# A change to a kernel

A Trainium2 kernel in raw Bass. Each change is traced through the code before it is run; then its result is given, and at the end why.

## The inputs

From the reference program:

~~~python
D_MODEL = 1024
BATCH = 1
SEQ = 512
DEPTH = 2
D_MIX = D_MODEL
W_CONV = D_MIX // 4
W_GLA = D_MIX // 4
W_MLA = D_MIX // 4
W_CFM = D_MIX // 4
SC_WIDTH = 3
GLA_HEADS = 4
GLA_DV = W_GLA // GLA_HEADS
GLA_DK = GLA_DV // 2
GLA_LOWRANK = 16
GLA_TAU = 16.0
GLA_CHUNK = 64
MLA_HEADS = 4
MLA_V_DIM = W_MLA // MLA_HEADS
MLA_NOPE = 64
MLA_ROPE = 32
MLA_Q_RANK = 256
MLA_KV_RANK = 128
ROPE_BASE = 10000.0
Q_BLOCK = 128
CFM_WIDTH = 31
D_FF = 2816
FFN_CONV_WIDTH = 3
DN_ALPHA = (2.0 * DEPTH) ** 0.25
DN_BETA = (8.0 * DEPTH) ** -0.25
EPS = 1e-5
SPLIT_SIZES = (
    W_CONV, W_CONV, W_CONV,
    GLA_HEADS * GLA_DK, GLA_HEADS * GLA_DK, W_GLA, W_GLA,
    GLA_LOWRANK, GLA_LOWRANK,
    MLA_Q_RANK, MLA_KV_RANK, MLA_ROPE,
    2 * W_CFM,
)
D_IN = sum(SPLIT_SIZES)
DEPTH_2 = 1
CTX_LEN = 256
GRID_W = 64
MIX_W = 2 * D_MODEL
SSD_HEADDIM = 64
SSD_W = 3 * MIX_W // 4
SSD_HEADS = SSD_W // SSD_HEADDIM
SSD_GROUPS = 4
SSD_HPG = SSD_HEADS // SSD_GROUPS
SSD_STATE = 128
def setup_inputs(seed=0):
    out = dict(first_inputs(seed))
    for name, value in second_inputs(seed + 1).items():
        if name != "x":
            out[name + "_2"] = value
    return out
def setup_inputs(seed=0):
    import zlib
    import numpy as np
    out = dict(_drawn_inputs(seed))
    spreads = {}
    factors = {'b_gla_a': 8.0,
     'g_gla_head': 6.704,
     'g_mla_q': 6.305,
     'g_mla_kv': 4.272,
     'g_cfm_ln': 5.17,
     'b_cfm_ln': 4.92,
     'g_branch': 3.417,
     'ctx_2': 7.158,
     'c_ctx_2': 8.0,
     'b_mod_2': 2.88,
     'norm1_w_2': 5.312,
     'norm2_w_2': 3.384,
     'conv_b_2': 21.996,
     'd_skip_2': 35.232,
     'ssd_norm_w_2': 6.205,
     'pool_scale_2': 2.799,
     'router_b_2': 6.975,
     'b1_2': 24.877,
     'b2_2': 64.0,
     'final_norm_w_2': 8.148}
    for name, (base, spread) in spreads.items():
        noise = np.random.default_rng([zlib.crc32(name.encode()), seed]).standard_normal(out[name].shape)
        drawn = base * np.exp(spread * noise) if base else spread * noise
        out[name] = jnp.asarray(drawn.astype(out[name].dtype))
    for name, factor in factors.items():
        out[name] = (out[name] * factor).astype(out[name].dtype)
    return out
~~~

## The kernel

This version passes the check below. Parts that the changes do not touch are left out, as marked.

~~~python
from contextlib import ExitStack
import numpy as np
import concourse.bass as bass
from concourse import mybir
P = 128
T = 512
TB = T // P
D = 1024
KD = D // P
DEPTH = 2
D_FF = 2816
KF = D_FF // P
# ... lines 13 to 21 left out
FFN_TAPS = 3
GLA_TAU = 16.0
GRID_W = 64
GRID_ROWS = T // GRID_W
POOL_WINDOWS = (2, 4, 8, 16)
POOL_PAD = max(POOL_WINDOWS) // 2
# ... lines 28 to 35 left out
GW = HPG * HEAD_W
XC = SSD_W // P
SSD_TAPS = 5
DT_W = 2 * SSD_HEADS
EXPERTS = 32
# ... lines 41 to 46 stand in the diff
SWIGLU_ALPHA = 1.702
SWIGLU_LIMIT = 7.0
MAX_BLOCKS = T * TOP_K // P + EXPERTS
ALPHA = (2.0 * DEPTH) ** 0.25
EPS = 1e-5
EPS2 = 1e-6
RING = 8
TILE = 1024
# ... lines 55 to 72 left out
def offsets(spec, start=0):
    out, at = {}, start
# ... lines 75 to 87 left out
class Count:
    def __init__(self, key, found, prefix=()):
        self.key, self.found, self.prefix, self.n = key, found, prefix, 0
    def note(self, *name):
        self.found[self.prefix + name] = (self.key, self.n)
    def up(self, *names):
        self.n += 1
        for name in names:
            self.note(*name)
        return 1
# ... lines 98 to 101 left out
def build(nc, io, marks, found):
    with ExitStack() as ctx:
# ... lines 104 to 107 left out
        pe_done, act_done, dve_done = sem("pe_done"), sem("act_done"), sem("dve_done")
# ... lines 109 to 124 left out
        s_ctx = sem("context_loaded")
        s_used = sem("weight_tile_used")
        s_tile = [sem(f"weight_slot{r}_loaded") for r in range(RING)]
# ... lines 128 to 133 left out
        ring = sb("ring", [P, RING, TILE])
        hT = sb("hT", [P, KD, T])
        x_at = -(-nc.sbuf_base // 32) * 32
        xT = sb("xT", [P, KD, T])
        sq = sb("sq", [P, KD, T])
        rows_sb = sb("rows", [P, NROWS])
# ... lines 140 to 148 left out
        work_at = -(-nc.sbuf_base // 32) * 32
# ... lines 150 to 153 left out
        def col(l, name, i=0):
            a = COMMON_AT[name][0] if l is None else at_ + l * LAYER_N + LAYER_AT[name][0]
            return cols[:, a + i:a + i + 1]
# ... lines 157 to 161 left out
            return rows_sb[:, a:a + n]
        place = [0]
        def region(n):
            place[0] += n
            assert place[0] <= WORK, place
# ... lines 167 to 172 stand in the diff
        kc = rows(HEADS)
        qc = rows(HEADS)
        vmla = rows(TB, MIX)
        score = rows(2)
        probs = rows(2)
        probs_t = region(2 * TB * T).rearrange("p (r s t) -> p r s t", s=TB, t=T)
        negmax, rsum = region(16), region(16)
        turned = rows(2)
        place[0] = mixer_start
        cpos = rows(2)
        khat = region(4 * P).rearrange("p (d r s) -> p d r s", d=2, r=2)
        qhat = region(4 * T).rearrange("p (d r t) -> p d r t", d=2, r=2)
        qdiag = region(2 * HEADS * T).rearrange("p (d j n) -> p d j n", d=2, j=TB)
        kdec = region(2 * NSUB * P).rearrange("p (d i s) -> p d i s", d=2, i=NSUB)
        amat23 = region(2 * TB * T).rearrange("p (h j t) -> p h j t", h=2, j=TB)
        amat01 = sq[:].rearrange("p (h j) t -> p h j t", h=2)
        spare = lambda name: proj[:, SLOT[name]:SLOT[name] + 2, :]
# ... lines 190 to 199 stand in the diff
        btok = rows(TB, GROUPS * P)
        y_start = place[0]
        xctx = rows(CB, SSD_W)
        bctx = rows(CB, GROUPS * P)
        place[0] = y_start
        ytok = rows(TB, SSD_W)
        states = rows(2, SSD_W)
        xw, xs = region(SSD_W), region(SSD_W)
        seg_at = place[0]
        seg_in = rows(2, HPG * P)
# ... lines 210 to 227 left out
        pooled = xs[:, 0:2 * T].rearrange("p (r t) -> p r t", t=T)
        def squares(width):
            if width == T:
                return sq[:]
            return sq[:, 0:KD * width // T, :].rearrange("p k t -> p (k t)").rearrange("p (k t) -> p k t", t=width)
# ... lines 233 to 241 stand in the diff
        sel = parts("sel", 1, P)[:, 0, :]
        picks = parts("picks", TB * EXPERTS, 4)[:].rearrange("p (b e) c -> p b e c", e=EXPERTS)
        picks_e = parts("picks_e", TB, 4)
        biases = parts("biases", 1, 3 * D)[:, 0, :]
        w_parts = [nc.alloc_sbuf_tensor_at(f"w_part{i}", [P, TILE], F32R, offset=x_at + 4 * i * TILE)[:] for i in range(8)]
        w_parts += [parts(f"w_part{8 + i}", 1, TILE)[:, 0, :] for i in range(2 * SPLITS - 8)]
        w_hi, w_lo = w_parts[0::2], w_parts[1::2]
        h2 = rows(TB, D)
        raw_at = place[0]
        block_rows = region(D)
# ... lines 252 to 277 left out
        def when(*name):
            return marks[name][1] if marks is not None else 1
# ... lines 280 to 290 left out
        def bank_of(*name):
            return banks[marks[("bank",) + name][1] if marks is not None else 0]
        @block.sync
        def _(sp):
            sp.dma_start(consts[:], io["consts"]).then_inc(s_in, 16)
            sp.dma_start(cols[:], io["cols"]).then_inc(s_in, 16)
            sp.dma_start(xT[:], io["x"].rearrange("p (k t) -> p k t", t=T)).then_inc(s_in, 16)
            sp.dma_start(pos_i[64:96, :], io["positions"].to_broadcast([32, T])).then_inc(s_in, 16)
            sp.dma_start(rows_sb[:], io["rows"].to_broadcast([P, NROWS])).then_inc(s_in, 16)
# ... lines 300 to 304 left out
            for n in range(n_tiles):
                if n >= RING:
                    sp.wait_ge(s_used, n + 1 - RING)
                sp.dma_start(ring[:, n % RING, :], io["wstream"][tile_at(n)]).then_inc(s_tile[n % RING], 16)
            def load(e, t, signal, count):
# ... lines 310 to 315 left out
                sp.dma_start(ring[:, t % RING, :], src).then_inc(s_tile[t % RING], 16)
# ... lines 317 to 329 left out
            last = blocks_but_last(sp)
            with sp.Fori(0, last) as i:
                loads(i, sp.value_load(table[0:1, 0, bass.ds(i + 1, 1)], min_val=0, max_val=EXPERTS - 1))
            loads(last, None)
            sp.wait_ge(s_put, last * 16 + 32)
            for b in range(TB):
                sp.dma_start(h2[:, b, :], y_rows[b * P:(b + 1) * P, :]).then_inc(s_sum, 16)
            sp.wait_ge(dve_done, when("normed", ("final",), KD - 1))
            sp.dma_start(io["out"].rearrange("p (k t) -> p k t", t=T), xT[:]).then_inc(s_out, 16)
            sp.wait_ge(s_out, 16)
        @block.gpsimd
        def _(pool):
            pool.wait_ge(dve_done, when("zeros"))
# ... lines 343 to 349 stand in the diff
            for half in range(2):
                for at, name, n in ((0, "b1", 2 * D), (2 * D, "b2", D)):
                    pool.dma_start(biases_raw[half * 32:half * 32 + 32, at:at + n], io[name]).then_inc(s_bias, 16)
            did = Count("pool", found)
            nc.gpsimd.iota(slot_row, pattern=[[P, TB]], base=T, channel_multiplier=1,
# ... lines 355 to 431 left out
            last = blocks_but_last(pool)
# ... lines 433 to 436 left out
        def _(pe):
            did = Count("pe", found)
            state = {"job": 0, "tile": 0, "pending": 0, "stream": 0, "mod": 0}
            holder = [None] * 8
            def bank(*name):
                b = state["job"] % 8
                state["job"] += 1
                if holder[b] is not None:
                    pe.wait_ge(*reached("free", *holder[b]))
                holder[b] = name
                found[("bank",) + name] = ("bank", b)
                return banks[b]
            def mm(out, l, r, start, stop, *full):
                ins = nc.tensor.matmul(out, l, r, start=start, stop=stop)
                if full:
                    ins.then_inc(pe_done, did.up(("full",) + full))
                elif state["pending"]:
                    ins.then_inc(s_used, state["pending"])
                    state["pending"] = 0
            def loaded(index):
                n = state["tile"]
                state["tile"] += 1
                found[("tile", n)] = ("tile", index)
                pe.wait_ge(s_tile[n % RING], 16 * (n // RING + 1))
                return ring[:, n % RING, :]
            def tile():
                if state["stream"] == MOD_AT:
                    state["stream"] += 6 * KD
                state["stream"] += 1
                return loaded(state["stream"] - 1)
            def modulation(part):
                out = bank("mod", part)
                first, n = MOD_PARTS[part]
# ... lines 470 to 478 left out
            def used(n=1):
                state["pending"] += n
# ... lines 481 to 486 left out
            def norm(tag, src, at, n, ones, center=True, width=T):
# ... lines 488 to 492 left out
                chunks(("var", tag), lambda k: ones, lambda k: squares(width)[:, at + k, :], n, width=width,
                       ready=("square", tag))
                if ("var", tag) in MOD_PARTS:
                    modulation(("var", tag))
            def running(kind, tag, src, k, ready):
                if k == 0:
                    state[kind] = bank(kind, tag)
                pe.wait_ge(*reached(*ready, k))
                mm(state[kind][:], ones_d, src[:, k, :], k == 0, k == KD - 1, *((kind, tag) if k == KD - 1 else ()))
            def project(name, ready=None):
                w = tile().rearrange("p (k m) -> p k m", m=P)
                chunks(name, lambda k: w[:, k, :], lambda k: hT[:, k, :], KD, ready=ready)
                used()
# ... lines 506 to 508 left out
            for l in range(DEPTH):
# ... lines 510 to 534 left out
                pe.wait_ge(dve_done, when("normed", ("kv", l), 0))
# ... lines 536 to 540 left out
                pe.wait_ge(dve_done, when("normed", ("q", l), 1))
# ... lines 542 to 604 left out
                for b in range(4):
                    pe.wait_ge(dve_done, when("normed", ("branch", l, b), 1))
                for m in range(KD):
                    w = tile().rearrange("p (k m) -> p k m", m=P)
                    chunks(("mix", l, m), lambda k: w[:, k, :], lambda k: yn[:, k, :], KD)
                    used()
                    if m > 0:
# ... lines 612 to 633 stand in the diff
            norm(("ctx1",), None, 0, KD, ones_d, center=False, width=CTX)
            norm(("x1",), None, 0, KD, ones_d, center=False)
            for k in range(KD):
                pe.wait_ge(act_done, when("norm_out", ("ctx1",), k))
                pe.wait_ge(act_done, when("norm_out", ("x1",), k))
            def turn(c):
                for kind, n, src in (("x", TB, conv_x[:, c % 2] if c < XC else b_t[:, c - XC]),
                                     ("c", CB, conv_c[:, c % 2])):
                    pe.wait_ge(act_done, when("conv_out", kind, c))
                    out = bank("tok", kind, c)
                    for b in range(n):
                        ins = nc.tensor.transpose(out[:, b * P:(b + 1) * P], src[:, b * P:(b + 1) * P], ident)
                    ins.then_inc(pe_done, did.up(("full", "tok", kind, c)))
# ... lines 647 to 671 left out
            for s, (d, kind, b) in enumerate(SCAN):
                if kind == "x":
# ... lines 674 to 691 left out
                    for g in range(GROUPS):
                        if g == 0:
                            pe.wait_ge(dve_done, when("state", SCAN_PREV[s]))
# ... lines 695 to 766 left out
            while state["stream"] < n_tiles:
# ... lines 768 to 795 left out
            def expert_block(i, more):
                turn_did = Count("pe", found, ("moe" if more else "moe_last",))
                def bias(out, at):
# ... lines 799 to 802 left out
                def product(t, left_hi, left_lo, out, k):
                    pe.wait_ge(s_lo, i * MOE_TILES + (t + 1))
                    hi, lo = w_hi[t % SPLITS], w_lo[t % SPLITS]
# ... lines 806 to 848 left out
            last = blocks_but_last(pe)
# ... lines 850 to 861 left out
        def _(act):
# ... lines 863 to 895 left out
            for l in range(DEPTH):
# ... lines 897 to 930 left out
                for b in range(TB):
                    act.wait_ge(pe_done, when("full", "mv", l, b))
                    act.wait_ge(act_done, did.n)
                    nc.scalar.activation(vmla[:, b, :], bank_of("mv", l, b)[:, 0:MIX], ACT.Copy).then_inc(act_done,
                        did.up(("free", "mv", l, b), ("mv_kept", l, b)))
                scale = (NOPE + ROPE) ** -0.5
                def turned_out(i):
# ... lines 938 to 940 left out
                    nc.scalar.activation(probs_t[:, h % 2, :, b * P:(b + 1) * P], bank_of("turn", l,
                        i)[:].rearrange("p (s t) -> p s t", t=P), ACT.Copy).then_inc(act_done, did.up(("free",
                        "turn", l, i), ("turned", l, i)))
                    if b == TB - 1:
# ... lines 945 to 947 left out
                        nc.scalar.activation(y[o:o + DV, 4 + h // 2, :], bank_of("yc", l, h)[o:o + DV, :],
                            ACT.Copy).then_inc(act_done, did.up(("free", "yc", l, h), ("yc", l, h)))
# ... lines 950 to 978 left out
                for j in range(TB):
                    for d in range(2):
                        if j > 0:
                            act.wait_ge(pe_done, when("full", "gdiag", l, j - 1, d))
                        for i in range(NSUB):
# ... lines 984 to 986 left out
                            nc.scalar.activation(kdec[:, d, i, s0:s1], cpos[:, d, j * P + s0:j * P + s1], ACT.Exp,
                                bias=cpos[:, d, a:a + 1], scale=-1.0).then_inc(act_done, did.up(*([("kdec_exp", l, j,
                                d)] if i == NSUB - 1 else [])))
                    for d in range(2):
                        if 0 < (TB - 1 - j, j)[d]:
# ... lines 992 to 996 left out
                            nc.scalar.activation(khat[:, d, j % 2, :], cpos[:, d, j * P:(j + 1) * P], ACT.Exp,
                                bias=cpos[:, d, a:a + 1], scale=-1.0).then_inc(act_done, did.up())
# ... lines 999 to 1001 left out
                    for h in range(HEADS):
                        act.wait_ge(pe_done, when("full", "goff", l, j, h))
                        src = bank_of("goff", l, j, h)
                        if j > 0:
                            act.wait_ge(act_done, did.n)
                            nc.scalar.activation(amat(h)[:, j, 0:j * P], src[:, 0:j * P],
                                ACT.Copy).then_inc(act_done, did.up(*([("free", "goff", l, j,
                                h)] if j == TB - 1 else [])))
                        if j < TB - 1:
                            act.wait_ge(act_done, did.n)
                            nc.scalar.activation(amat(h)[:, j, (j + 1) * P:T], src[:, (j + 1) * P:T],
                                ACT.Copy).then_inc(act_done, did.up(("free", "goff", l, j, h)))
                did.note("amat_off", l)
                for h in range(HEADS):
# ... lines 1016 to 1019 left out
                    nc.scalar.activation(proj[o:o + DV, SLOT["b0"] + h // 2, :], src[o:o + DV, :],
                        ACT.Copy).then_inc(act_done, did.up(("free", "yb", l, h)))
# ... lines 1022 to 1029 left out
                shifted(("cfm", l), proj, y[:, 6:8, :], 2, lambda k: col(l, "cfm_b", k), ACT.Silu)
                for b, ready in enumerate((("ya", l), ("yb_gated", l), None, None)):
                    if ready:
                        act.wait_ge(dve_done, when(*ready))
                    else:
                        act.wait_ge(act_done, did.n)
                    for k in range(2):
                        act.wait_ge(act_done, did.n)
                        nc.scalar.activation(sq[:, 2 * b + k, :], y[:, 2 * b + k, :], ACT.Square).then_inc(act_done,
                            did.up(("square", ("branch", l, b), k)))
# ... lines 1040 to 1045 stand in the diff
                    if c >= 2:
                        act.wait_ge(dve_done, when("act_ff", l, c - 2))
                    act.wait_ge(act_done, did.n)
# ... lines 1049 to 1066 stand in the diff
            for tag, src, width in ((("ctx1",), hc, CTX), (("x1",), hT, T)):
                if width == T:
                    act.wait_ge(pe_done, when("full", "var", ("ctx1",)))
                for k in range(KD):
                    act.wait_ge(act_done, did.n)
# ... lines 1072 to 1075 left out
            shifted(("x1",), xT, xT, KD, lambda k: modv[:, k, 0:1])
            def convolved(c):
# ... lines 1078 to 1080 left out
                nc.scalar.activation(dst, conv_x[:, c % 2], ACT.Silu, bias=col2("conv_b", c)).then_inc(act_done,
# ... lines 1082 to 1087 left out
            def to_tokens(c):
                for kind, n, xd, bd in (("x", TB, xtok, btok), ("c", CB, xctx, bctx)):
                    dst, o = (xd, c * P) if c < XC else (bd, (c - XC) * P)
                    act.wait_ge(pe_done, when("full", "tok", kind, c))
                    act.wait_ge(act_done, did.n)
                    nc.scalar.activation(dst[:, :, o:o + P], bank_of("tok", kind, c)[:,
                        0:n * P].rearrange("p (b m) -> p b m", m=P), ACT.Copy).then_inc(act_done, did.up(("free",
                        "tok", kind, c), ("tokens", kind, c)))
            act.wait_ge(dve_done, when("pads2"))
            for c in range(XC + 2 * GROUPS):
                for kind, pad, width in (("x", pad_x, T), ("c", pad_c, CTX)):
                    if kind == "c" and c >= XC + GROUPS:
                        continue
                    if c >= 2:
                        act.wait_ge(dve_done, when("conv", kind, c - 2))
                    act.wait_ge(pe_done, when("full", "chan", kind, c))
                    act.wait_ge(act_done, did.n)
                    nc.scalar.activation(pad[:, c % 2, 2:width + 2], bank_of("chan", kind, c)[:, 0:width],
                        ACT.Copy).then_inc(act_done, did.up(("free", "chan", kind, c), ("chan_kept", kind, c)))
# ... lines 1107 to 1115 left out
            nc.scalar.activation(dt[:], dt[:], ACT.Ln, bias=const("ones")[:, 0:1]).then_inc(act_done,
# ... lines 1117 to 1125 left out
            nc.scalar.activation(flat(cs), bank_of("cs")[:, 0:NB * DT_W], ACT.Copy).then_inc(act_done,
# ... lines 1127 to 1147 left out
            for cg in range(SSD_W // 512):
                for b in range(TB):
                    i = cg * TB + b
                    if i >= 2:
                        act.wait_ge(dve_done, when("gated", i - 2))
# ... lines 1153 to 1158 left out
            for b in range(TB):
                act.wait_ge(dve_done, when("gated", (SSD_W // 512 - 1) * TB + b))
# ... lines 1161 to 1167 left out
            for g in range(4):
# ... lines 1169 to 1172 left out
                nc.scalar.activation(pool_in[:, g % 2, :, POOL_PAD:POOL_PAD + GRID_W], bank_of("pool",
                    g)[:].rearrange("p (r t) -> p r t", t=GRID_W), ACT.Copy).then_inc(act_done, did.up(("free",
# ... lines 1175 to 1263 left out
            last = blocks_but_last(act)
# ... lines 1265 to 1273 left out
        def _(dve):
            did = Count("dve", found)
            norms = []
            def modulated(part):
                first, n = MOD_PARTS[part]
# ... lines 1279 to 1290 left out
            def centre(tag, src, n):
                dve.wait_ge(pe_done, when("full", "mean", tag))
                mean = bank_of("mean", tag)
# ... lines 1294 to 1363 left out
            for l in range(DEPTH):
# ... lines 1365 to 1410 left out
                    nc.vector.tensor_copy(qc[0:NOPE, h, :], src[0:NOPE, :]).then_inc(dve_done, did.up(("free", "qh",
                        l, h)))
# ... lines 1413 to 1443 left out
                for d in range(2):
                    dve.wait_ge(act_done, when("la_log", l, d))
                    dve.wait_ge(dve_done, did.n)
                    nc.vector.scalar_tensor_tensor(out=z_la[:, d, :], in0=z_la[:, d, :], scalar=0.0, in1=e_la[:, d,
                        :], op0=ALU.min, op1=ALU.subtract).then_inc(dve_done, did.up())
# ... lines 1449 to 1461 left out
                for d in range(2):
# ... lines 1463 to 1468 left out
                    nc.vector.tensor_tensor(z_la[:, d, :].rearrange("p (n s) -> p n s", s=SUB), pos, anchor,
                        ALU.subtract).then_inc(dve_done, did.up(("qdiag_arg", l)))
# ... lines 1471 to 1528 left out
                dve.wait_ge(act_done, when("norm_out", ("cfm", l), 1))
                for b in range(4):
                    scaled(("branch", l, b), yn[:, 2 * b:2 * b + 2, :], y[:, 2 * b:2 * b + 2, :], 2,
                           lambda k: col(l, "branch_g", 2 * b + k))
                for m in range(KD):
                    dve.wait_ge(pe_done, when("full", "mix", l, m))
                    dve.wait_ge(dve_done, did.n)
                    nc.vector.scalar_tensor_tensor(out=xT[:, m, :], in0=hT[:, m, :], scalar=ALPHA, in1=bank_of("mix",
                        l, m)[:], op0=ALU.mult, op1=ALU.add).then_inc(dve_done, did.up(("free", "mix", l, m),
                        ("norm_in", ("ln1", l), m)))
                dve.wait_ge(dve_done, did.n)
                centre(("ln1", l), xT, KD)
                scaled(("ln1", l), xT, xT, KD, lambda k: col(l, "ln1_g", k))
# ... lines 1542 to 1578 stand in the diff
            for i, (section, which, name) in enumerate(((1, 1, "norm1_w"), (1, 0, "norm1_w"), (4, 0, "norm2_w"))):
                dve.wait_ge(dve_done, did.n)
                nc.vector.scalar_tensor_tensor(out=gains[:, i, :], in0=modv[:, section * KD:(section + 1) * KD,
                    which], scalar=1.0, in1=col2(name, 0, KD), op0=ALU.add, op1=ALU.mult).then_inc(dve_done,
                    did.up())
            def rms_scaled(tag, dst, src, gain, width=T):
                inv = inverse(tag, width)
                for k in range(KD):
                    nc.vector.scalar_tensor_tensor(out=dst[:, k, :], in0=src[:, k, :], scalar=gain(k), in1=inv,
                        op0=ALU.mult, op1=ALU.mult).then_inc(dve_done, did.up(("normed", tag, k), *([("normed_all",
# ... lines 1589 to 1602 left out
            def convolve(c):
                kinds = [("x", pad_x, conv_x, T), ("c", pad_c, conv_c, CTX)][:2 if c < XC + GROUPS else 1]
                for kind, pad, dst, width in kinds:
                    dve.wait_ge(act_done, when("chan_kept", kind, c))
# ... lines 1607 to 1637 left out
            nc.vector.tensor_tensor(flat(wdec), bank_of("total")[:, 0:NB * DT_W], flat(cs),
                ALU.subtract).then_inc(dve_done, did.up(("wdec_arg",)))
            dve.wait_ge(act_done, when("wdec_exp"))
            dve.wait_ge(dve_done, did.n)
            nc.vector.tensor_tensor(wdec[:], wdec[:], dt[:], ALU.mult).then_inc(dve_done, did.up(("free", "total")))
# ... lines 1643 to 1646 left out
            for s, (d, kind, b) in enumerate(SCAN):
# ... lines 1648 to 1713 left out
                first = s < 2
# ... lines 1715 to 1724 left out
                        nc.vector.tensor_copy(st, src).then_inc(dve_done, did.up(("free", "st", s, g), ("state", s)))
                    else:
                        dve.wait_ge(dve_done, did.n)
                        nc.vector.tensor_tensor(st, st, src, ALU.add).then_inc(dve_done, did.up(("free", "st", s, g),
                            ("state", s)))
# ... lines 1730 to 1738 left out
                    nc.vector.tensor_tensor(v, v, zs[:, i % 2, :], ALU.mult).then_inc(dve_done, did.up(("gated", i)))
# ... lines 1740 to 1745 left out
            for g, window in enumerate(POOL_WINDOWS):
# ... lines 1747 to 1751 left out
                lo, hi = POOL_PAD - window // 2 + 1, POOL_PAD + GRID_W + window // 2 - 1
# ... lines 1753 to 1756 left out
                while 2 * half < window:
                    lo, hi = lo + half, hi - half
# ... lines 1759 to 1865 left out
            nc.vector.tensor_tensor(table_f[r, 1, :], number, table_f[r, 1, :], ALU.subtract).then_inc(dve_done,
# ... lines 1867 to 1884 left out
            def rest_of_tile(i, t):
                dve.wait_ge(s_hi, i * MOE_TILES + (t + 1))
                nc.vector.tensor_tensor(w_lo[t % SPLITS], ring[:, t % RING, :], w_hi[t % SPLITS].bitcast(F32),
                                        ALU.subtract).then_inc(s_lo, 1)
            for t in range(SPLITS):
                dve.wait_ge(s_hi, t + 1)
                nc.vector.tensor_tensor(w_lo[t % SPLITS], ring[:, t % RING, :], w_hi[t % SPLITS].bitcast(F32),
                                        ALU.subtract).then_inc(s_lo, 1)
            for half in range(2):
                c = slice(4 * half, 4 * half + 4)
                dve.wait_ge(act_done, when("first_xg_hi", half))
                nc.vector.tensor_tensor(xg_lo[:, c, :], by_slot((6, 0)[half]), xg_hi[:, c, :].bitcast(F32),
                    ALU.subtract).then_inc(dve_done, did.up(("first_xg_kept",)))
            def expert_block(i, more):
# ... lines 1899 to 1913 left out
                def rest_of_act(half):
                    c = slice(4 * half, 4 * half + 4)
                    dve.wait_ge(moe_act_done, in_turn(i, "act_hi", half, more=more))
                    nc.vector.tensor_tensor(act_lo[:, c, :], by_slot(6 + half), act_hi[:, c, :].bitcast(F32),
                        ALU.subtract).then_inc(moe_dve_done, turn_did.up(("act_lo", half)))
# ... lines 1919 to 1930 left out
                if more:
                    for half in range(2):
                        c = slice(4 * half, 4 * half + 4)
                        dve.wait_ge(moe_act_done, in_turn(i, "xg_hi", half, more=more))
                        nc.vector.tensor_tensor(xg_lo[:, c, :], by_slot((6, 0)[half]), xg_hi[:, c, :].bitcast(F32),
                            ALU.subtract).then_inc(moe_dve_done, turn_did.up(("xg_kept", half)))
# ... lines 1937 to 1940 left out
            last = blocks_but_last(dve)
            with dve.Fori(0, last) as i:
                expert_block(i, True)
            expert_block(last, False)
            for m in range(KD):
                dve.wait_ge(pe_done, when("full", "sums", m))
                nc.vector.scalar_tensor_tensor(out=hT[:, m, :], in0=bank_of("sums", m), scalar=modv[:, 5 * KD + m, 0:1],
                    in1=hT[:, m, :], op0=ALU.mult, op1=ALU.add).then_inc(dve_done, did.up(("summed", m),
                    ("free", "sums", m)))
# ... lines 1950 to 1955 stand in the diff
        spots += [(("kv", l), 1)]
        spots += [(("gla", l, j), n) for j, n in enumerate((10, 1, 1, 1))]
        spots += [(("yb", l), 2), (("cfm", l), 2), (("var", ("branch", l, 3)), 4)]
        spots += [(("var", (name, l)), 1) for name in ("ln1", "ln2")]
    first = 0
    for part, n in spots:
        MOD_PARTS[part] = (first, n)
        first += n
    assert first == 6 * KD, first
# ... lines 1965 to 1989 left out
    full = -(-k // 8) * 8
# ... lines 1991 to 1995 left out
def layer_tiles(inp, l):
    w = inp["w_in"][l]
    zeros = lambda n: np.zeros((D, n), w.dtype)
    cut, at = {}, 0
# ... lines 2000 to 2013 left out
    up = np.zeros((P, 512), w.dtype)
# ... lines 2015 to 2046 left out
def layout(inputs):
# ... lines 2048 to 2058 left out
    rows = [inp["dt_bias_2"], inp["a_log_2"], inp["d_skip_2"], inp["router_b_2"]]
# ... lines 2060 to 2069 left out
def kernel(**inputs):
# ... lines 2071 to 2073 left out
    def program(marks):
# ... lines 2075 to 2078 left out
        found = {}
# ... lines 2080 to 2085 left out
~~~

## The check

Each version is built for the chip and then run in the instruction-level simulator with its race detector on. The run must end, and the outputs must be finite and agree with the reference within bounds. A version can fail by a data race, a semaphore race, a deadlock, NaN or inf, wrong values, a read of memory that it has not written, or a refusal by the build. The simulator fills memory that was never written with NaN and refuses most reads of bytes that still belong to an earlier tile. The race detector takes semaphore waits and drains, with what follows from them, as order. Queue order serves between TensorE's matmuls and transposes, except in the row-tile case below; on another engine it does not order a compute instruction's write after an earlier compute instruction's read, whatever the distance. It also counts as data races, when nothing orders them, two engines on one PSUM bank and 32-partition quadrant, reads included; two matmuls from different row tiles of one tiling mode into one bank and quadrant; and two Pool instructions in which different Q7 cores both read or both write the same 16 partitions, the cores being counted from each operand's start partition. A wait on an engine's compute instruction covers its earlier compute instructions. Most reads of SBUF or PSUM bytes last written under another tensor's name are refused, padding included.

## Change 1, to the kernel above

~~~diff
--- before.py
+++ after.py
@@ -41,6 +41,8 @@
 TOP_K = 4
 SPLITS = 6
 MOE_TILES = 3 * KD
+NSPLIT = 3
+ACT_SLOTS = 9
 ROWS_X = 2 * T
 NO_LOGIT = -3e38
 PICKED = 3e38
@@ -167,6 +169,9 @@
             return work[:, place[0] - n:place[0]]
         def rows(n, t=T):
             return region(n * t).rearrange("p (c t) -> p c t", t=t)
+        def parts(name, n, t):
+            region(n * t)
+            return nc.alloc_sbuf_tensor_at(name, [P, n, t], F32R, offset=work_at + 4 * (place[0] - n * t))
         proj = rows(len(PROJ))
         vtok = rows(TB, MIX)
         mixer_start = place[0]
@@ -190,10 +195,15 @@
         z_la, cneg, e_la, dtmp = spare("c0"), spare("h0"), spare("cq0"), spare("gate0")
         yn = proj[:, 0:KD, :]
         place[0] = 0
-        act_ff = rows(KF)
+        act_hi_ff, act_lo_ff = parts("act_hi_ff", ACT_SLOTS, T), parts("act_lo_ff", ACT_SLOTS, T)
         ubuf = rows(4, T + 2)
         cbuf = rows(4)
         gbuf = rows(2)
+        h_hi, h_lo = parts("h_hi", KD, T), parts("h_lo", KD, T)
+        split_parts = [parts(f"split_part{i}", 1, TILE)[:, 0, :] for i in range(2)]
+        split_parts += [nc.alloc_sbuf_tensor_at(f"split_part{2 + i}", [P, TILE], F32R,
+                                                offset=x_at + 4 * (KD * T + i * TILE))[:] for i in range(4)]
+        split_hi, split_lo = split_parts[0::2], split_parts[1::2]
         y = xT
         place[0] = 0
         xtok = rows(TB, SSD_W)
@@ -233,9 +243,6 @@
         def amat(h):
             return (amat01 if h < 2 else amat23)[:, h % 2]
         place[0] = 0
-        def parts(name, n, t):
-            region(n * t)
-            return nc.alloc_sbuf_tensor_at(name, [P, n, t], F32R, offset=work_at + 4 * (place[0] - n * t))
         xg_hi, xg_lo = parts("xg_hi", KD, P), parts("xg_lo", KD, P)
         act_hi, act_lo = parts("act_hi", KD, P), parts("act_lo", KD, P)
         pick = parts("pick", TB, P)
@@ -343,7 +350,7 @@
             pool.dma_start(y_rows.rearrange("(g p) d -> p g d", p=P),
                            padc[:].rearrange("p a t -> p (a t)")[:, 0:D].unsqueeze(1).to_broadcast(
                                [P, ROWS_X // P, D])).then_inc(s_put, 16)
-            pool.wait_ge(pe_done, when("full", "mix", DEPTH - 1, KD - 1))
+            pool.wait_ge(pe_done, when("full", "down", DEPTH - 1, FFN_PARTS - 1, KD - 1))
             pool.dma_start(hc, io["ctx"].rearrange("p (k t) -> p k t", t=CTX)).then_inc(s_ctx, 16)
             pool.wait_ge(pe_done, when("full", "out2", KD - 1))
             pool.dma_start(iota, io["iota"]).then_inc(s_iota, 16)
@@ -612,22 +619,68 @@
                         running("mean", ("ln1", l), xT, m - 1, ("norm_in", ("ln1", l)))
                 running("mean", ("ln1", l), xT, KD - 1, ("norm_in", ("ln1", l)))
                 norm(("ln1", l), xT, 0, KD, ones_d)
-                for c in range(KF):
-                    project(("up", l, c, 0), ready=("norm_out", ("ln1", l)) if c == 0 else None)
-                    project(("up", l, c, 1))
-                for m in range(KD):
-                    out = bank("down", l, m)
-                    for k in range(KF):
-                        if k % 8 == 0:
-                            w = tile().rearrange("p (k m) -> p k m", m=P)
+                first = state["stream"]
+                def split_tile(t):
+                    kind, a, b = FFN_SEQ[t]
+                    found[("split", l, t)] = ("tile", state["tile"])
+                    loaded(first + (2 * a + b if kind == "up" else 2 * KF + 3 * b + a))
+                    pe.wait_ge(act_done, when("w_hi", l, t))
+                    return split_hi[t % NSPLIT], split_lo[t % NSPLIT]
+                def three(out, hi, lo, x_hi, x_lo, at, k, start, stop, *full):
+                    w = slice(at * P, (at + 1) * P)
+                    mm(out[:], hi[:, w], x_hi[:, k, :], start, False)
+                    mm(out[:], lo[:, w], x_hi[:, k, :], False, False)
+                    mm(out[:], hi[:, w], x_lo[:, k, :], False, stop, *full)
+                def first_pair():
+                    (hi0, lo0), (hi1, lo1) = split_tile(0), split_tile(1)
+                    outs = [bank("up", l, 0, v) for v in range(2)]
+                    for v, hi in enumerate((hi0, hi1)):
+                        for k in range(KD):
+                            if v == 0:
+                                pe.wait_ge(act_done, when("h_hi", l, k))
+                            mm(outs[v][:], hi[:, k * P:(k + 1) * P], h_hi[:, k, :], k == 0, False)
+                    for v, lo in enumerate((lo0, lo1)):
+                        pe.wait_ge(dve_done, when("w_lo", l, v))
+                        for k in range(KD):
+                            mm(outs[v][:], lo[:, k * P:(k + 1) * P], h_hi[:, k, :], False, False)
+                    for v, hi in enumerate((hi0, hi1)):
+                        for k in range(KD):
+                            if v == 0:
+                                pe.wait_ge(dve_done, when("h_lo", l, k))
+                            mm(outs[v][:], hi[:, k * P:(k + 1) * P], h_lo[:, k, :], False, k == KD - 1,
+                               *(("up", l, 0, v) if k == KD - 1 else ()))
+                        did.note("split_used", l, v)
+                    used(2)
+                def up(t, c, v):
+                    hi, lo = split_tile(t)
+                    pe.wait_ge(dve_done, when("w_lo", l, t))
+                    out = bank("up", l, c, v)
+                    for k in range(KD):
+                        three(out, hi, lo, h_hi, h_lo, k, k, k == 0, k == KD - 1,
+                              *(("up", l, c, v) if k == KD - 1 else ()))
+                    did.note("split_used", l, t)
+                    used()
+                def down(t, p, m):
+                    hi, lo = split_tile(t)
+                    pe.wait_ge(dve_done, when("w_lo", l, t))
+                    out = bank("down", l, p, m)
+                    for c in range(8 * p, min(8 * p + 8, KF)):
                         if m == 0:
-                            pe.wait_ge(dve_done, when("act_ff", l, k))
-                        mm(out[:], w[:, k % 8, :], act_ff[:, k, :], k == 0, k == KF - 1,
-                           *(("down", l, m) if k == KF - 1 else ()))
-                        if k % 8 == 7 or k == KF - 1:
-                            used()
-                    if m > 0:
-                        running("mean", ("ln2", l), xT, m - 1, ("norm_in", ("ln2", l)))
+                            pe.wait_ge(dve_done, when("act_ff", l, c))
+                        last = c in (8 * p + 7, KF - 1)
+                        three(out, hi, lo, act_hi_ff, act_lo_ff, c % 8, c % ACT_SLOTS, c == 8 * p, last,
+                              *(("down", l, p, m) if last else ()))
+                    did.note("split_used", l, t)
+                    used()
+                first_pair()
+                for t, (kind, a, b) in enumerate(FFN_SEQ):
+                    if kind == "up" and t > 1:
+                        up(t, a, b)
+                    if kind == "down":
+                        down(t, a, b)
+                        if a == FFN_PARTS - 1 and b > 0:
+                            running("mean", ("ln2", l), xT, b - 1, ("norm_in", ("ln2", l)))
+                state["stream"] = first + 2 * KF + 3 * KD
                 running("mean", ("ln2", l), xT, KD - 1, ("norm_in", ("ln2", l)))
                 norm(("ln2", l), xT, 0, KD, ones_d)
             assert state["mod"] == 6 * KD
@@ -1040,6 +1093,18 @@
                 for b in range(4):
                     deviation(("branch", l, b))
                 layer_norm(("ln1", l), xT, KD)
+                def round_tile_ff(t):
+                    n = when("split", l, t)
+                    act.wait_ge(s_tile[n % RING], 16 * (n // RING + 1))
+                    act.wait_ge(pe_done, when("split_used", l, t - NSPLIT) if t >= NSPLIT else when("full", "var", ("ln1", l)))
+                    nc.scalar.activation(split_hi[t % NSPLIT], ring[:, n % RING, :], ACT.Copy).then_inc(act_done,
+                        did.up(("w_hi", l, t)))
+                for t in range(NSPLIT):
+                    round_tile_ff(t)
+                for k in range(KD):
+                    act.wait_ge(dve_done, when("normed", ("ln1", l), k))
+                    nc.scalar.activation(h_hi[:, k, :], xT[:, k, :], ACT.Identity, bias=col(l, "ln1_b", k)).then_inc(
+                        act_done, did.up(("h_hi", l, k)))
                 shifted(("ln1", l), xT, hT, KD, lambda k: col(l, "ln1_b", k))
                 def gated(c):
                     act.wait_ge(dve_done, when("conv_ff", l, c, 0))
@@ -1049,18 +1114,27 @@
                     nc.scalar.activation(gbuf[:, c % 2, :], cbuf[:, 2 * c % 4, :], ACT.Silu).then_inc(act_done,
                         did.up(("silu_ff", l, c)))
                 act.wait_ge(dve_done, when("pads_ff", l))
-                for c in range(KF):
-                    for v in range(2):
-                        i = 2 * c + v
-                        if i >= 4:
-                            act.wait_ge(dve_done, when("conv_ff", l, c - 2, v))
-                        act.wait_ge(pe_done, when("full", "up", l, c, v))
-                        act.wait_ge(act_done, did.n)
-                        nc.scalar.activation(ubuf[:, i % 4, 1:T + 1], bank_of("up", l, c, v)[:],
-                            ACT.Copy).then_inc(act_done, did.up(("free", "up", l, c, v), ("up_kept", l, c, v)))
-                    if c >= 1:
-                        gated(c - 1)
-                gated(KF - 1)
+                def round_act_ff(c):
+                    act.wait_ge(dve_done, when("prod_ff", l, c))
+                    nc.scalar.activation(act_hi_ff[:, c % ACT_SLOTS, :], gbuf[:, c % 2, :], ACT.Copy).then_inc(act_done,
+                        did.up(("act_hi_ff", l, c)))
+                for t, (kind, c, v) in enumerate(FFN_SEQ):
+                    if 1 <= t < len(FFN_SEQ) - 2:
+                        round_tile_ff(t + 2)
+                    if kind == "down":
+                        continue
+                    i = 2 * c + v
+                    if i >= 4:
+                        act.wait_ge(dve_done, when("conv_ff", l, c - 2, v))
+                    act.wait_ge(pe_done, when("full", "up", l, c, v))
+                    act.wait_ge(act_done, did.n)
+                    nc.scalar.activation(ubuf[:, i % 4, 1:T + 1], bank_of("up", l, c, v)[:],
+                        ACT.Copy).then_inc(act_done, did.up(("free", "up", l, c, v), ("up_kept", l, c, v)))
+                    if c > 0:
+                        (gated, round_act_ff)[v](c - 1)
+                    if i == 2 * KF - 1:
+                        gated(c)
+                        round_act_ff(c)
                 layer_norm(("ln2", l), xT, KD)
                 shifted(("ln2", l), xT, hT, KD, lambda k: col(l, "ln2_b", k))
             act.wait_ge(s_ctx, 16)
@@ -1542,37 +1616,71 @@
                 dve.wait_ge(pe_done, when("full", "mix", l, KD - 1))
                 nc.vector.memset(ubuf[:, :, 0:1], 0.0).then_inc(dve_done, did.up())
                 nc.vector.memset(ubuf[:, :, T + 1:T + 2], 0.0).then_inc(dve_done, did.up(("pads_ff", l)))
-                for c in range(KF):
-                    for v in range(2):
-                        dve.wait_ge(act_done, when("up_kept", l, c, v))
-                        i = 2 * c + v
-                        if v == 0 and c >= 2:
-                            dve.wait_ge(act_done, when("silu_ff", l, c - 2))
-                        w = lambda j: col(l, "ffn_w", (v * KF + c) * FFN_TAPS + j)
+                def rest_of_tile_ff(t):
+                    n = when("split", l, t)
+                    dve.wait_ge(act_done, when("w_hi", l, t))
+                    nc.vector.tensor_tensor(split_lo[t % NSPLIT], ring[:, n % RING, :], split_hi[t % NSPLIT].bitcast(F32),
+                        ALU.subtract).then_inc(dve_done, did.up(("w_lo", l, t)))
+                for t in range(2):
+                    rest_of_tile_ff(t)
+                for k in range(KD):
+                    dve.wait_ge(act_done, when("h_hi", l, k))
+                    nc.vector.scalar_tensor_tensor(out=h_lo[:, k, :], in0=xT[:, k, :], scalar=col(l, "ln1_b", k),
+                        in1=h_hi[:, k, :].bitcast(F32), op0=ALU.add, op1=ALU.subtract).then_inc(dve_done,
+                        did.up(("h_lo", l, k)))
+                rest_of_tile_ff(2)
+                def conv_ff(c, v):
+                    dve.wait_ge(act_done, when("up_kept", l, c, v))
+                    i = 2 * c + v
+                    if v == 0 and c >= 2:
+                        dve.wait_ge(act_done, when("silu_ff", l, c - 2))
+                    w = lambda j: col(l, "ffn_w", (v * KF + c) * FFN_TAPS + j)
+                    dve.wait_ge(dve_done, did.n)
+                    nc.vector.tensor_scalar(cbuf[:, i % 4, :], ubuf[:, i % 4, 0:T], w(0), None,
+                        ALU.mult).then_inc(dve_done, did.up())
+                    for j in range(1, FFN_TAPS):
                         dve.wait_ge(dve_done, did.n)
-                        nc.vector.tensor_scalar(cbuf[:, i % 4, :], ubuf[:, i % 4, 0:T], w(0), None,
-                            ALU.mult).then_inc(dve_done, did.up())
-                        dve.wait_ge(dve_done, did.n)
-                        dve.wait_ge(dve_done, did.n)
-                        nc.vector.scalar_tensor_tensor(out=cbuf[:, i % 4, :], in0=ubuf[:, i % 4, 1:T + 1],
-                            scalar=w(1), in1=cbuf[:, i % 4, :], op0=ALU.mult, op1=ALU.add).then_inc(dve_done,
-                            did.up())
-                        dve.wait_ge(dve_done, did.n)
-                        dve.wait_ge(dve_done, did.n)
-                        nc.vector.scalar_tensor_tensor(out=cbuf[:, i % 4, :], in0=ubuf[:, i % 4, 2:T + 2],
-                            scalar=w(2), in1=cbuf[:, i % 4, :], op0=ALU.mult, op1=ALU.add).then_inc(dve_done,
-                            did.up(("conv_ff", l, c, v)))
-                    dve.wait_ge(dve_done, did.n)
+                        nc.vector.scalar_tensor_tensor(out=cbuf[:, i % 4, :], in0=ubuf[:, i % 4, j:T + j], scalar=w(j),
+                            in1=cbuf[:, i % 4, :], op0=ALU.mult, op1=ALU.add).then_inc(dve_done,
+                            did.up(*([("conv_ff", l, c, v)] if j == FFN_TAPS - 1 else [])))
+                def product_ff(c):
                     dve.wait_ge(act_done, when("silu_ff", l, c))
                     dve.wait_ge(dve_done, did.n)
-                    nc.vector.tensor_tensor(act_ff[:, c, :], gbuf[:, c % 2, :], cbuf[:, (2 * c + 1) % 4, :],
-                        ALU.mult).then_inc(dve_done, did.up(("act_ff", l, c)))
-                for m in range(KD):
-                    dve.wait_ge(pe_done, when("full", "down", l, m))
-                    dve.wait_ge(dve_done, did.n)
-                    nc.vector.scalar_tensor_tensor(out=xT[:, m, :], in0=hT[:, m, :], scalar=ALPHA,
-                        in1=bank_of("down", l, m)[:], op0=ALU.mult, op1=ALU.add).then_inc(dve_done, did.up(("free",
-                        "down", l, m), ("norm_in", ("ln2", l), m)))
+                    nc.vector.tensor_tensor(gbuf[:, c % 2, :], gbuf[:, c % 2, :], cbuf[:, (2 * c + 1) % 4, :],
+                        ALU.mult).then_inc(dve_done, did.up(("prod_ff", l, c)))
+                def rest_of_act_ff(c):
+                    dve.wait_ge(act_done, when("act_hi_ff", l, c))
+                    dve.wait_ge(dve_done, did.n)
+                    if c >= ACT_SLOTS:
+                        old = (c - ACT_SLOTS) // 8
+                        dve.wait_ge(pe_done, when("full", "down", l, old, KD - 1))
+                    nc.vector.tensor_tensor(act_lo_ff[:, c % ACT_SLOTS, :], gbuf[:, c % 2, :],
+                        act_hi_ff[:, c % ACT_SLOTS, :].bitcast(F32), ALU.subtract).then_inc(dve_done,
+                        did.up(("act_ff", l, c)))
+                for t, (kind, a, b) in enumerate(FFN_SEQ):
+                    if 1 <= t < len(FFN_SEQ) - 2:
+                        rest_of_tile_ff(t + 2)
+                    if kind == "up":
+                        if a > 0 and b == 1:
+                            rest_of_act_ff(a - 1)
+                        conv_ff(a, b)
+                        if a > 0 and b == 0:
+                            product_ff(a - 1)
+                        if 2 * a + b == 2 * KF - 1:
+                            product_ff(a)
+                            rest_of_act_ff(a)
+                        continue
+                    dve.wait_ge(pe_done, when("full", "down", l, a, b))
+                    dve.wait_ge(dve_done, did.n)
+                    names = [("free", "down", l, a, b)] + ([("norm_in", ("ln2", l), b)] if a == FFN_PARTS - 1 else [])
+                    if a == 0:
+                        dve.wait_ge(act_done, when("norm_out", ("ln1", l), b))
+                        nc.vector.scalar_tensor_tensor(out=xT[:, b, :], in0=hT[:, b, :], scalar=ALPHA,
+                            in1=bank_of("down", l, a, b)[:], op0=ALU.mult, op1=ALU.add).then_inc(dve_done,
+                            did.up(*names))
+                    else:
+                        nc.vector.tensor_tensor(xT[:, b, :], xT[:, b, :], bank_of("down", l, a, b)[:],
+                            ALU.add).then_inc(dve_done, did.up(*names))
                 dve.wait_ge(dve_done, did.n)
                 centre(("ln2", l), xT, KD)
                 scaled(("ln2", l), xT, xT, KD, lambda k: col(l, "ln2_g", k))
@@ -1950,6 +2058,12 @@
             rms_scaled(("final",), xT, hT, lambda k: col2("final_w", k))
 MOD_AT = DEPTH * (len(PROJ) + 4 + KD + 2 * KF + -(-KF // 8) * KD)
 MOD_PARTS = {}
+FFN_PARTS = -(-KF // 8)
+FFN_SEQ = []
+for _p in range(FFN_PARTS):
+    _cs = range(8 * _p + (_p > 0), min(8 * _p + 9, KF))
+    FFN_SEQ += [("up", _c, _v) for _c in _cs for _v in range(2)]
+    FFN_SEQ += [("down", _p, _m) for _m in range(KD)]
 def _mod_parts():
     spots = []
     for l in range(DEPTH):
~~~

### Trace

1. Hunks in order.
   - Constants: `NSPLIT = 3`, `ACT_SLOTS = 9`.
   - `parts` moves above the layouts.
   - `act_ff` is replaced by F32R `act_hi_ff`/`act_lo_ff` (9 slots each). `h_hi`, `h_lo` and six split tiles are added, four of them at `x_at + 4 * (KD * T + i * TILE)`.
   - Pool: the `hc` load waits for the last `down` instead of the last `mix`.
   - PE: each FFN product becomes three matmuls, and the work follows `FFN_SEQ`.
   - ACT: `round_tile_ff`, `h_hi`, `round_act_ff`.
   - DVE: `rest_of_tile_ff`, `h_lo`, `rest_of_act_ff`, and partial sums into `xT`.
   - Module level: `FFN_PARTS`, `FFN_SEQ`.

2. Space. In floats: 4608+4608 = 9216; `ubuf` to 11272; `cbuf` to 13320; `gbuf` to 14344; `h_hi` to 18440; `h_lo` to 22536; two split parts to 24584. The old end was 16392. `WORK` and the mixer sizes are left out, so the total against `assert place[0] <= WORK` cannot be formed. The four other parts fill 4·1024 = 4096 floats directly after `xT`, which is exactly `sq`. The older `w_parts` already place eight tiles over `xT` and `sq` in this way.

3. Sequence. `FFN_PARTS` = 3. The ups are c 0..8, then down 0; c 9..16, then down 1; c 17..21, then down 2. That gives 44+24 = 68 tiles. Rounds t = 0, 1, 2 come first, then t+2 for t = 1..65, reaching 67, so every tile is rounded once. Stream indices: up is `2*a+b`; down is `2*KF+3*b+a`, which matches the old m-major order with three tiles per m. Afterwards `state["stream"]` is set to `first+44+24`, the same advance `MOD_AT` counts.

4. Ring. The ring tile is now read by ACT and DVE rather than by matmuls. Can SP overwrite it early? `used()` follows matmuls after PE's wait on `w_lo` for t. `w_lo` follows DVE's read of the ring, which follows `w_hi`, after ACT's read. The `s_used` increment rides on a later matmul. ACT waits `s_tile[n % RING]` for the same 16·(n//8+1) as PE, and the next increment of that slot cannot come before this release. No semaphore race. Rounding runs about two tiles ahead, within a ring of eight.

5. Split slots. Rounding t=3 writes slot 0 and waits `split_used` 0. In `first_pair` that name is noted after the full increment of up(0,0), by which time hi0 and lo0 have been used. For t=67 the wait is on `split_used` 64, noted after a `down` increment. DVE's write of `split_lo` follows `w_hi`, so it inherits the wait. DVE's read of the old `split_hi` precedes the `w_lo` for which PE waited.

6. First use of the `sq` bytes. Rounds 0..2 wait `full var ln1`: PE has then read all squares, and PE had waited on ACT's squares, which follow DVE's `centre`. The ln2 squares rewrite `sq` only after the ln2 mean, which follows the last down. `split_part0`/`1` inherit the same cover over mixer accesses. The body of `inverse` is left out; nothing printed puts its scratch in `sq`.

7. `h_hi`/`h_lo`. ACT waits `normed` k; DVE waits `h_hi` k and computes (xT+b)−h_hi. PE waits each `h_hi` k in the first v==0 loop and each `h_lo` k in the third loop; later ups follow on the same queue. The Trainium skill says matmuls start and complete in program order. Reads find bytes written under those names.

8. Activation slots. Does `round_act_ff(9)` overwrite slot 0 while down 0 reads it, given that it waits only on `prod_ff`? On ACT it is called at (up, 10, 1), after `act.wait_ge(pe_done, when("full", "up", l, c, v))` for c=10, v=1. That matmul follows all of down 0 on PE, and the wait covers earlier instructions. c=17 reuses slot 8, read by down 1; it is rounded at (up, 18, 1), after down 1. c=16 reuses slot 7, read by down 0, at (up, 17, 1). `act_lo_ff` has its own wait: old=0 for c=9..16, old=1 for 17..21. Both closed.

9. `gbuf`/`cbuf`/`ubuf`. `gated(c)` waits `act_ff` c−2, which follows both the ACT rounding and the DVE subtraction of the old `gbuf` slot. `product_ff` works in place after `silu_ff`, and `round_act_ff` waits `prod_ff`. DVE's conv waits `silu_ff` c−2, and ACT waits conv c−2 before refilling `ubuf`. The removed waits were duplicates. The pads are set again in each layer.

10. Cyclic waits, middle trip (up, a, 1) as t.
    - ACT: round t+2 needs PE t−1, then full up t, then `prod_ff` a−1.
    - DVE: `rest_of_tile` t+2, then `rest_of_act_ff` a−1 needs ACT's rounding; then conv a.
    - `prod_ff` a−1 came in DVE step t−1, needing `silu_ff` a−1 from ACT step t−1. PE t needs `w_lo` t from DVE step t−2.
    - No cycle.
    - Last up: ACT does round_act 20, gated 21, round_act 21. DVE does rest 20, conv, product 21, rest 21; `gated(21)` needs `act_ff` 19 and conv(21,0), both earlier. Down 2 then needs `act_ff` 21.
    - Down 0 needs `act_ff` 7, produced at (up, 8, 1), which precedes it.

11. PSUM. Each output starts once on its own bank: `start` at k==0 or c==8p, and every later one of the three products is false. `first_pair` interleaves two groups, but in two banks, so neither start clears the other's written-bits. Mean of ln2: one mean bank, six downs and the variance make eight jobs; a ninth waits for `free`.

12. `xT`. The a==0 write waits `norm_out` b, issued after ACT's `h_hi` reads, and waits `did.n` after DVE's `h_lo` reads. a=1 and 2 add in place with `did.n`; only a==2 announces `norm_in`. PE's running mean reads b−1 after that.

13. `hc`. The last down covers every PE read of `h` and split tiles; the ACT and DVE accesses there preceded PE's waits. ACT still waits `s_ctx`.

14. Operands: F32R tiles are written by ACT or DVE before the matmuls and read through `.bitcast(F32)` on DVE; each DVE sum takes one PSUM input. hi·hi + lo·hi + hi·lo drops only lo·lo, a tiny term.

15. Forecast: no fault appears in the printed lines. The riskiest new access is the ACT write to a reused `act_hi_ff` slot, closed by ACT's wait on `full up` of a later tile. What is left open is the unseen `WORK` size and where scratch or once-written pads lie.

Verdict before the run: it passes the check (chance of passing: 83 in 100).

### Result

The version passed the check. It also gave the right result on a Trainium2 chip.

## Why change 1 passed

A near version failed with a data race:

~~~text
RaceCondition: Single-core race (core 0)
WRITE(h_lo_52) without proper synchronization with prior op WRITE(sb_work) that updates context_loaded to 16, but this WRITE only waited on context_loaded >= 0. The prior op is SDMA packets on SWDGE queue 0 (qPoolDynamic) engines 0,1,2,3,4,5,6,7,8,9,10,11,12,13,14,15 (#1 on engine 0).
Prior Instruction I-1194 :  PL DMACopy wait:S[pe_done]>=338 out=[dt.float32@sb_work_set+20480:[[26016, 128], [1, 2048]]] in=[dt.float32@in_ctx_set:[[2048, 128], [1, 2048]]] queue=qPoolDynamic mode=Copy oob_is_err=True cce_op=AluOpType.bypass single_packet=False ant_dge_precooked=False  update:S[context_loaded]+=16
[cut]
~~~

From that version to this one:

~~~diff
--- before.py
+++ after.py
@@ -351,5 +351,5 @@
                            padc[:].rearrange("p a t -> p (a t)")[:, 0:D].unsqueeze(1).to_broadcast(
                                [P, ROWS_X // P, D])).then_inc(s_put, 16)
-            pool.wait_ge(pe_done, when("full", "mix", DEPTH - 1, KD - 1))
+            pool.wait_ge(pe_done, when("full", "down", DEPTH - 1, FFN_PARTS - 1, KD - 1))
             pool.dma_start(hc, io["ctx"].rearrange("p (k t) -> p k t", t=CTX)).then_inc(s_ctx, 16)
             pool.wait_ge(pe_done, when("full", "out2", KD - 1))
~~~

The place that broke in the near version was the context load. The message puts `hc` at `sb_work_set+20480`, 2048 floats wide, in rows of 26016. From the printed sizes `h_lo` spans floats 18440 to 22536, so all of `hc` (20480 to 22528) lies inside it.

The near version started that DMA after the last `mix`, at `pe_done>=338`. In that layer DVE writes `h_lo` later, having waited on `h_hi` and on nothing from the load. The message reports exactly this: a write of `h_lo_52` unordered with the DMA that raises `context_loaded`.

Here the load waits on `when("full", "down", DEPTH - 1, FFN_PARTS - 1, KD - 1)`. PE issues that matmul after every matmul that reads `h_lo`, and those follow `pe.wait_ge(dve_done, when("h_lo", l, k))`. Writes and reads of the bytes are therefore over before the DMA starts. ACT then waits `s_ctx`.

The kernel before the change could load after `mix` because its FFN buffers ended at float 16392, below 20480. The deciding rule is in the code and the message: a DMA into reused bytes must be ordered, by semaphore waits or drains and what follows from them, after the last compute instruction that used them. The Trainium skill adds that matmuls complete in program order.

The trace in hindsight. The forecast was right. Step 13 decided it: "The last down covers every PE read of `h` and split tiles" and the earlier ACT and DVE accesses. It did not place `hc`, whose lines are left out; the message puts it inside `h_lo` alone, since the split parts in `work` begin at 22536.

The open total of step 2 is settled: 24584 floats fit in a row of 26016. Step 6 rested on the unseen body of `inverse`; the pass shows no conflict there. Step 15 ranked the reused `act_hi_ff` slot as riskiest; the near run shows the context load as a place that did break.

To carry over. When a change enlarges one phase's buffers in a shared work area, check every prefetch DMA into that area for a later phase: its wait must cover the last use of the bytes the larger buffers now occupy.
